# A change to a kernel

A Trainium2 kernel in raw Bass for eight cores. Each change is traced through the code before it is run; then its result is given, and at the end why.

## The reference

~~~python
import jax, jax.numpy as jnp
from jax import lax
import numpy as np
D_MODEL = 1024
BATCH = 8
SEQ = 2048
DEPTH = 1
DEC_BATCH = 128
DEC_SEQ = 1
PAST_LEN = 16384
PAGE_SIZE = 128
EXPAND = 2
D_MIX = EXPAND * D_MODEL
D_POOL = D_MIX // 2
D_RET = D_MIX - D_POOL
POOL_WINDOWS = (2, 4, 8, 16)
N_POOL_GROUPS = len(POOL_WINDOWS)
POOL_GROUP = D_POOL // N_POOL_GROUPS
POOL_BUF = max(POOL_WINDOWS) - 1
N_HEADS = 8
HEAD_DIM = D_RET // N_HEADS
D_IN_PROJ = 2 * D_POOL + 4 * D_RET
N_META = 16
CHUNK = 128
ROPE_BASE = 10000.0
EPS = 1e-6
kernel_name = "hymba_pool_retention_step"
def rms_norm(x, w):
    xf = x.astype(jnp.float32)
    y = xf * lax.rsqrt(jnp.mean(xf * xf, axis=-1, keepdims=True) + EPS)
    return (y * w.astype(jnp.float32)).astype(x.dtype)
def retention_log_decay():
    return jnp.log(1.0 - 2.0 ** (-5.0 - jnp.arange(N_HEADS, dtype=jnp.float32)))
def rotary(x, pos):
    half = HEAD_DIM // 2
    inv = ROPE_BASE ** (-jnp.arange(half, dtype=jnp.float32) / half)
    ang = pos.astype(jnp.float32)[:, None] * inv[None, :]
    cos, sin = jnp.cos(ang), jnp.sin(ang)
    x1, x2 = x[..., :half], x[..., half:]
    return jnp.concatenate([x1 * cos - x2 * sin, x1 * sin + x2 * cos], axis=-1)
def split_heads(t):
    b, L, _ = t.shape
    return t.reshape(b, L, N_HEADS, HEAD_DIM).transpose(0, 2, 1, 3)
def layer_inputs(h, norm_w, w_in, pos):
    hn = rms_norm(h, norm_w)
    proj = hn @ w_in
    o1 = D_POOL
    o2 = 2 * D_POOL
    o3 = o2 + D_RET
    o4 = o3 + D_RET
    o5 = o4 + D_RET
    u, gp, q, k, v, gr = jnp.split(proj, [o1, o2, o3, o4, o5], axis=-1)
    q = rotary(split_heads(q).astype(jnp.float32), pos)
    k = rotary(split_heads(k).astype(jnp.float32), pos) * (HEAD_DIM ** -0.5)
    v = split_heads(v).astype(jnp.float32)
    return u, gp, q, k, v, gr
def pool_mixer(u, buf, pos, w_grp, scale):
    b, L, _ = u.shape
    ext = jnp.concatenate([buf, u], axis=1).astype(jnp.float32)
    c = jnp.concatenate([jnp.zeros((b, 1, D_POOL), jnp.float32), jnp.cumsum(ext, axis=1)], axis=1)
    end = c[:, POOL_BUF + 1:]
    parts = []
    for g, w in enumerate(POOL_WINDOWS):
        sl = slice(g * POOL_GROUP, (g + 1) * POOL_GROUP)
        start = c[:, POOL_BUF + 1 - w: POOL_BUF + 1 - w + L, sl]
        cnt = jnp.minimum(pos + 1, w).astype(jnp.float32)[None, :, None]
        parts.append((end[..., sl] - start) / cnt)
    pooled = jnp.concatenate(parts, axis=-1) - u.astype(jnp.float32)
    pooled = pooled.reshape(b, L, N_POOL_GROUPS, POOL_GROUP)
    mixed = jnp.einsum("blgc,gcd->blgd", pooled, w_grp.astype(jnp.float32)).reshape(b, L, D_POOL)
    mixed = mixed * scale.astype(jnp.float32)
    return mixed.astype(u.dtype), ext[:, -POOL_BUF:].astype(u.dtype)
def retention_block(S, q, k, v, log_g):
    L = q.shape[2]
    idx = jnp.arange(L, dtype=jnp.float32)
    diff = idx[:, None] - idx[None, :]
    dmask = jnp.where(diff >= 0, jnp.exp(log_g[:, None, None] * jnp.maximum(diff, 0.0)), 0.0)
    scores = jnp.einsum("bhld,bhmd->bhlm", q, k) * dmask[None]
    inner = jnp.einsum("bhlm,bhmv->bhlv", scores, v)
    q_dec = q * jnp.exp(log_g[:, None] * (idx[None, :] + 1.0))[None, :, :, None]
    cross = jnp.einsum("bhld,bhdv->bhlv", q_dec, S)
    k_dec = k * jnp.exp(log_g[:, None] * (L - 1.0 - idx[None, :]))[None, :, :, None]
    S_new = jnp.exp(log_g * L)[None, :, None, None] * S + jnp.einsum("bhld,bhlv->bhdv", k_dec, v)
    return S_new, inner + cross
def retention_prompt(q, k, v, log_g):
    b, h, L, d = q.shape
    S0 = jnp.zeros((b, h, d, d), jnp.float32)
    S, o_meta = retention_block(S0, q[:, :, :N_META], k[:, :, :N_META], v[:, :, :N_META], log_g)
    n_chunks = (L - N_META) // CHUNK
    def to_chunks(t):
        return t[:, :, N_META:].reshape(b, h, n_chunks, CHUNK, d).transpose(2, 0, 1, 3, 4)
    def step(s, xs):
        return retention_block(s, xs[0], xs[1], xs[2], log_g)
    S, o_chunks = lax.scan(step, S, (to_chunks(q), to_chunks(k), to_chunks(v)))
    o_rest = o_chunks.transpose(1, 2, 0, 3, 4).reshape(b, h, n_chunks * CHUNK, d)
    return S, jnp.concatenate([o_meta, o_rest], axis=2)
def merge_branches(pool_o, gp, ret_o, gr, ret_norm_w, w_out):
    b, h, L, d = ret_o.shape
    rn = ret_o * lax.rsqrt(jnp.mean(ret_o * ret_o, axis=-1, keepdims=True) + EPS)
    rn = rn.transpose(0, 2, 1, 3).reshape(b, L, D_RET) * ret_norm_w.astype(jnp.float32)
    ret_y = (rn * jax.nn.silu(gr.astype(jnp.float32))).astype(pool_o.dtype)
    pool_y = pool_o * jax.nn.silu(gp)
    return jnp.concatenate([pool_y, ret_y], axis=-1) @ w_out
def setup_inputs(seed: int = 0) -> dict:
    key = jax.random.key(seed)
    ks = jax.random.split(key, 12)
    f32 = jnp.float32
    nrm = jax.random.normal
    return {
        "x_prompt": nrm(ks[0], (BATCH, SEQ, D_MODEL), f32),
        "x_sample": nrm(ks[1], (DEC_BATCH, DEC_SEQ, D_MODEL), f32),
        "state_ret": nrm(ks[2], (DEPTH, DEC_BATCH, N_HEADS, HEAD_DIM, HEAD_DIM), f32),
        "state_pool": nrm(ks[3], (DEPTH, DEC_BATCH, POOL_BUF, D_POOL), f32),
        "meta_tokens": nrm(ks[4], (N_META, D_MODEL), f32),
        "norm_w": 1.0 + 0.1 * nrm(ks[5], (DEPTH, D_MODEL), f32),
        "w_in": nrm(ks[6], (DEPTH, D_MODEL, D_IN_PROJ), f32) * D_MODEL ** -0.5,
        "w_pool": nrm(ks[7], (DEPTH, N_POOL_GROUPS, POOL_GROUP, POOL_GROUP), f32) * POOL_GROUP ** -0.5,
        "pool_scale": 1.0 + 0.1 * nrm(ks[8], (DEPTH, D_POOL), f32),
        "ret_norm_w": 1.0 + 0.1 * nrm(ks[9], (DEPTH, D_RET), f32),
        "w_out": nrm(ks[10], (DEPTH, D_MIX, D_MODEL), f32) * D_MIX ** -0.5,
        "final_norm_w": 1.0 + 0.1 * nrm(ks[11], (D_MODEL,), f32),
    }
def reference(x_prompt, x_sample, state_ret, state_pool, meta_tokens, norm_w, w_in, w_pool,
              pool_scale, ret_norm_w, w_out, final_norm_w):
    log_g = retention_log_decay()
    b_p = x_prompt.shape[0]
    meta = jnp.broadcast_to(meta_tokens.astype(x_prompt.dtype)[None], (b_p, N_META, D_MODEL))
    h_p = jnp.concatenate([meta, x_prompt], axis=1)
    pos_p = jnp.arange(h_p.shape[1], dtype=jnp.int32)
    h_s = x_sample
    pos_s = PAST_LEN + jnp.arange(x_sample.shape[1], dtype=jnp.int32)
    ret_p, ret_s, buf_p_list, buf_s_list = [], [], [], []
    for l in range(DEPTH):
        u, gp, q, k, v, gr = layer_inputs(h_p, norm_w[l], w_in[l], pos_p)
        buf0 = jnp.zeros((b_p, POOL_BUF, D_POOL), u.dtype)
        pool_o, buf_p = pool_mixer(u, buf0, pos_p, w_pool[l], pool_scale[l])
        S_p, ret_o = retention_prompt(q, k, v, log_g)
        h_p = h_p + merge_branches(pool_o, gp, ret_o, gr, ret_norm_w[l], w_out[l])
        u, gp, q, k, v, gr = layer_inputs(h_s, norm_w[l], w_in[l], pos_s)
        pool_o, buf_s = pool_mixer(u, state_pool[l].astype(u.dtype), pos_s, w_pool[l], pool_scale[l])
        S_s, ret_o = retention_block(state_ret[l].astype(jnp.float32), q, k, v, log_g)
        h_s = h_s + merge_branches(pool_o, gp, ret_o, gr, ret_norm_w[l], w_out[l])
        ret_p.append(S_p)
        ret_s.append(S_s)
        buf_p_list.append(buf_p)
        buf_s_list.append(buf_s)
    y_prompt = rms_norm(h_p, final_norm_w)[:, N_META:]
    y_sample = rms_norm(h_s, final_norm_w)
    ret_state_prompt = jnp.stack(ret_p, axis=0).astype(state_ret.dtype)
    ret_state_sample = jnp.stack(ret_s, axis=0).astype(state_ret.dtype)
    pool_buf_prompt = jnp.stack(buf_p_list, axis=0).astype(state_pool.dtype)
    pool_buf_sample = jnp.stack(buf_s_list, axis=0).astype(state_pool.dtype)
    return (y_prompt, y_sample, ret_state_prompt, ret_state_sample, pool_buf_prompt, pool_buf_sample)
~~~

## The kernel

This version passes the check below. Parts that the changes do not touch are left out, as marked.

~~~python
from contextlib import ExitStack
import numpy as np
import concourse.bass as bass
import concourse.mybir as mybir
from concourse.bass_utils import run_bass_kernel_spmd
F32 = mybir.dt.float32
BF16 = mybir.dt.bfloat16
ALU = mybir.AluOpType
AF = mybir.ActivationFunctionType
D = 1024
NH = 8
HD = 128
SEQ = 2048
NMETA = 16
NS = 16
PAST = 16384
EPS = 1e-6
NT = SEQ // 128
ENGS = ["pe", "act", "dve", "pool", "sp"]
WINS = (2, 4, 8, 16)
GAM = [1.0 - 2.0 ** (-5.0 - h) for h in range(NH)]
class Bank:
    def __init__(self):
        self.i = None
        self.users = []
class Task:
    def __init__(self, eng, fn, reads, writes, sem, cost, size, bias):
        self.eng, self.fn, self.reads, self.writes = eng, fn, list(reads), list(writes)
        self.sem, self.cost, self.size, self.bias = sem, cost, size, bias
        self.pre, self.suc = set(), set()
        self.queue, self.qsuc = None, []
class Prog:
# ... lines 33 to 43 left out
    def sb(self, name, shape, dt):
        return self.stack.enter_context(self.nc.sbuf_tensor(name, list(shape), dt))
    def ps(self, name, shape, dt):
        return self.stack.enter_context(self.nc.psum_tensor(name, list(shape), dt))
    def op(self, eng, fn, reads=(), writes=(), sem=None, cost=0.2, size=0, bias=0.0, queue=None):
        t = Task(eng, fn, reads, writes, sem, cost, size, bias)
        if queue is not None:
            t.queue = self.heads.get(queue)
            self.heads[queue] = t
        self.tasks.append(t)
        return t
    def graph(self):
        lw, rd = {}, {}
        for t in self.tasks:
# ... lines 58 to 60 left out
            for b in t.writes:
                if b in lw:
                    t.pre.add(lw[b])
                for r in rd.get(b, ()):
                    t.pre.add(r)
            t.pre.discard(t)
# ... lines 67 to 74 left out
        for i, t in enumerate(self.tasks):
            t.i = i
            for p in t.pre:
                p.suc.add(t)
            if t.queue is not None:
                t.queue.qsuc.append(t)
    def lag(self, p, t):
        if p.size:
            return 2.0 + p.size / HBM
        if p.eng == "pe":
            return 0.06 if t.eng == "pe" else 0.25
        return 0.07
    def outside(self, b):
# ... lines 88 to 94 left out
        while todo:
# ... lines 96 to 98 left out
            inner.add(t)
            if t is not first:
                todo.extend(p for p in t.pre if p in down)
        return {p for t in inner if t is not first for p in t.pre} - inner
    def schedule(self):
        self.graph()
# ... lines 105 to 109 left out
        for t in tasks:
            t.takes = None
            for b in t.writes:
                if isinstance(b, Bank) and b.users[0] is t:
                    t.takes = b
                    need[t] = self.outside(b)
        left = {t: len(t.pre) + (t.queue is not None) for t in tasks}
        est = {t: 0.0 for t in tasks}
        ready = {e: set() for e in ENGS}
# ... lines 119 to 121 left out
        free = {e: 0.0 for e in ENGS}
        wire = {"sp": 0.0, "pool": 0.0}
        done = set()
        order = []
        def bank_at(t):
            best = None
            for i in range(8):
                o = owner[i]
                if o is None:
                    at = 0.0
                elif all(u in done for u in o.users):
                    at = max(u.end for u in o.users) + 0.07
                else:
                    continue
                if best is None or at < best[0]:
                    best = (at, i)
            return best
        while len(done) < len(tasks):
            pick = None
            for e in ENGS:
# ... lines 142 to 144 left out
                for t in ready[e]:
                    s = max(est[t], free[e])
                    if t.takes is not None:
                        if not need[t] <= done:
                            continue
                        ba = bank_at(t)
                        if ba is None:
                            continue
                        s = max(s, ba[0])
# ... lines 154 to 157 left out
                s, t = max((c for c in cand if c[0] <= lo + SLACK[e]), key=lambda c: (c[1].rank, -c[1].i))
                if pick is None or s < pick[0]:
                    pick = (s, t)
            s, t = pick
            if t.takes is not None:
                t.takes.i = bank_at(t)[1]
                owner[t.takes.i] = t.takes
# ... lines 165 to 168 left out
            if t.size:
                q = t.eng
                o = "pool" if q == "sp" else "sp"
                at = max(t.end, wire[q])
                both = max(0.0, min(wire[o] - at, 2 * t.size / HBM))
                wire[q] = at + t.size / HBM + both / 2
                if q == "sp":
                    wire[o] += both / 2
                t.end = wire[q] + 1.9
# ... lines 178 to 197 left out
    def place(self, t):
        def name(b):
            return "b%d" % b.i if isinstance(b, Bank) else b
        eng, sem = t.eng, t.sem
        rds, wrs = [name(b) for b in t.reads], [name(b) for b in t.writes]
        semkey = sem or eng
        inc = 16 if sem is not None else 1
        deps = {}
        def add(ev):
            if ev is not None and deps.get(ev[0], 0) < ev[1]:
                deps[ev[0]] = ev[1]
        for b in rds:
            add(self.last_w.get(b))
        for b in wrs:
            add(self.last_w.get(b))
            for ev in self.readers.get(b, ()):
                add(ev)
        if eng == "pool" and sem is None:
            add(("pool", self.cnt.get("pool", 0)))
        w = self.waited[eng]
        for k, v in deps.items():
            if w.get(k, 0) < v:
                self.streams[eng].append(("wait", k, v))
                w[k] = v
        newv = self.cnt.get(semkey, 0) + inc
        self.cnt[semkey] = newv
        self.streams[eng].append(("ins", t.fn, semkey, inc))
# ... lines 225 to 230 left out
    def finish(self):
        for k, v in self.cnt.items():
            if self.waited["sp"].get(k, 0) < v:
                self.streams["sp"].append(("wait", k, v))
                self.waited["sp"][k] = v
    def emit(self):
        nc = self.nc
        for k in self.cnt:
            self.sems[k] = self.stack.enter_context(nc.semaphore("s_" + k))
        block = self.stack.enter_context(nc.Block())
        def run(e, name):
            for item in self.streams[name]:
                if item[0] == "wait":
                    e.wait_ge(self.sems[item[1]], item[2])
                else:
                    _, fn, semkey, inc = item
                    fn(e).then_inc(self.sems[semkey], inc)
        @block.tensor
        def _(e):
            run(e, "pe")
        @block.scalar
        def _(e):
            run(e, "act")
        @block.vector
        def _(e):
            run(e, "dve")
        @block.gpsimd
        def _(e):
            run(e, "pool")
        @block.sync
        def _(e):
            run(e, "sp")
HBM = 320e3
MARGIN = 0.4
SLACK = {"pe": 0.15, "act": 0.1, "dve": 0.1, "pool": 0.05, "sp": 0.05}
def c_pe(n, cols):
    return n * (max(cols / 2400.0, 0.025) + 0.0025)
def c_act(n, cols, ptr=0, acc=0):
    c = 0.186 + cols * 0.000833 + 0.093 * ptr + 0.21 * acc
    return c + (n - 1) * (c - 0.105)
def c_dve(n, cols, rate=1.0, ptr=0):
    c = 0.150 + cols / (960.0 * rate) + 0.06 * ptr
    return c + (n - 1) * (c - 0.075)
class Buf:
    def __init__(self, ap, k):
        self.ap = ap
        self.k = list(k)
TX = 4
WORD = [(10, 11, 6, 7), (8, 9, 4, 5), (2, 3, 0, 1)]
def build_program():
    nc = bass.Bass("TRN2", target_bir_lowering=False)
    def din(name, shape):
        return nc.dram_tensor(name, list(shape), F32, kind="ExternalInput").ap()
    def dout(name, shape):
        return nc.dram_tensor(name, list(shape), F32, kind="ExternalOutput").ap()
    x = din("x", [SEQ, D])
    meta = din("meta", [NMETA, D])
    xs = din("xs", [NS, D])
    S_in = din("S_in", [NH, HD, NS, HD])
    pool_in = din("pool_in", [NS * 15, D])
    normw_col = din("normw_col", [128, 8])
    w_in = din("w_in", [D, 6 * D])
    w_pool = din("w_pool", [4, 256, 256])
    pool_scale = din("pool_scale", [1, D])
    retw_col = din("retw_col", [128, 8])
    w_out = din("w_out", [2 * D, D])
    finw = din("finw", [1, D])
    c_ident = din("c_ident", [128, 128])
    c_cs = din("c_cs", [NT + 1, 128, 128])
    c_dec = din("c_dec", [128, 32])
    c_mask = din("c_mask", [128, 128])
    c_band = din("c_band", [128, 640])
    c_csel = din("c_csel", [128, 192])
    y = dout("y", [SEQ, D])
    ys = dout("ys", [NS, D])
    Sp = dout("Sp", [NH, HD, HD])
    Ss = dout("Ss", [NH, HD, NS, HD])
    pbp = dout("pbp", [15, D])
    pbs = dout("pbs", [NS, 15, D])
    P = Prog(nc)
    TM = 48
# ... lines 312 to 322 left out
    csb = [P.sb("cs%d" % i, [128, 128], F32) for i in range(4)]
    xA_t = P.sb("xA", [128, D], F32)
    xr_t = P.sb("xr", [128, D], F32)
    F0_t = P.sb("F0", [128, D], F32)
    F1_t = P.sb("F1", [128, 512], F32)
    hn_t = P.sb("hn", [128, D], BF16)
    W0 = P.sb("W0", [128, D], BF16)
    pl_t = W0
    hnT_t = P.sb("hnTs", [128, 2 * D], BF16)
    u_t = P.sb("us", [128, 2 * D], BF16)
# ... lines 333 to 354 left out
    rs_r = P.sb("rs_r", [128, 8], F32)
    ss_f = P.sb("ss_f", [128, 1], F32)
    rs_f = P.sb("rs_f", [128, 1], F32)
    ss_s = P.sb("ss_s", [128, 1], F32)
    rs_s = P.sb("rs_s", [128, 1], F32)
    pp = P.ps("pp", [128, 4096], F32)
    ppb = pp[:].bitcast(BF16)
    def bk(b):
        return pp[:, b.i * 512:(b.i + 1) * 512]
    def bkb(b):
        return ppb[:, b.i * 1024:(b.i + 1) * 1024]
    def wo(i):
        return Buf(w_out_bf[:, i, :], ["wo%d" % i, "wo%db" % i])
    def wof(i):
        return Buf(w_out_bf[:, i, :].bitcast(F32), ["wo%d" % i, "wo%db" % i])
    def wof2(i):
        return Buf(w_out_bf[:, i:i + 2, :].rearrange("p a b -> p (a b)").bitcast(F32),
                   ["wo%d" % i, "wo%db" % i, "wo%d" % (i + 1), "wo%db" % (i + 1)])
    def sck(a, n):
        return ["sc%d%s" % (i, z) for i in range(a, a + n) for z in ("", "h")]
    def sc(a, n):
        return Buf(scr[:, a * 512:(a + n) * 512], sck(a, n))
    def scy(a):
        return Buf(scr[:, a * 512:(a + 4) * 512], sck(a, 4))
    def scf(a, n):
        return Buf(scr[:, a * 512:(a + n) * 512].bitcast(F32), sck(a, n))
    xA = Buf(xA_t[:, :], ["xA", "xAs", "xAm", "xAh"])
    xr = Buf(xr_t[:, :], ["xr0", "xr1", "xr2", "xr3"])
    xrb = xr_t[:].bitcast(BF16)
    F0h = [Buf(F0_t[:, 0:512], ["f0a"]), Buf(F0_t[:, 512:1024], ["f0b"])]
    F1 = Buf(F1_t[:, :], ["f1"])
    Fsets = ([(F0h[0], F1), (wof(12), wof(13)), (wof(14), wof(15))], [(F0h[0], F1), (F0h[1], F1)])
    Fmode, fr = [0], [0]
    def nextF():
        fs = Fsets[Fmode[0]]
        fr[0] += 1
        return fs[fr[0] % len(fs)]
    WOK = ["wo%d%s" % (i, z) for i in range(16) for z in ("", "b")]
    yTk = ["yT%d" % i for i in range(8)]
    hnb = Buf(hn_t[:, :], ["hn"])
    ryb = Buf(ry_t[:, :], ["ryA", "ryB"])
    hnT = {0: Buf(xrb[:, 1024:1024 + 8 * TM], ["xr2"]), 3: Buf(xrb[:, 0:1024], ["xr0", "xr1"]),
           1: Buf(hnT_t[:, 0:D], ["hnT0"]), 2: Buf(hnT_t[:, D:2 * D], ["hnT1"])}
    for t in range(4, NT + 1):
        hnT[t] = Buf(hnT_t[:, (t % 2) * D:(t % 2 + 1) * D], ["hnT%d" % (t % 2)])
    uB = {0: Buf(uM_t[:, :], ["uMA", "uMB"])}
    plB = {}
    for t in range(1, NT + 1):
        uB[t] = Buf(u_t[:, (t % 2) * D:(t % 2 + 1) * D], ["u%dA" % (t % 2), "u%dB" % (t % 2)])
        plB[t] = wo(15) if t <= 3 else Buf(pl_t[:, :], ["W0A", "W0B"])
    qdb = Buf(qd_t[:, :], ["qdA", "qdB"])
    kdB = {0: Buf(kdM_t[:, :], ["kdMA", "kdMB"])}
    vB = {0: Buf(vM_t[:, :], ["vMA", "vMB"])}
    GB = {}
    sgB = {}
    yTB = {}
    for t in range(1, NT + 1):
        if t <= 3:
            o = 4 * (t - 1)
            GB[t], kdB[t], vB[t] = wo(o), wo(o + 1), wo(o + 2)
            sgB[t] = wo(11 + t)
            yTB[t] = (Buf(yT_t[:, :], yTk), scy(0), scy(4))[t - 1]
        else:
            GB[t], vB[t] = Buf(G_t[:, :], ["GA", "GB"]), Buf(v_t[:, :], ["vA", "vB"])
            sgB[t] = Buf(sgp_t[:, :], ["sgA", "sgB"])
            kdB[t] = Buf(kd_t[:, :], ["kdA", "kdB"])
            yTB[t] = Buf(yT_t[:, :], yTk)
    csB = {t: Buf(csb[t % 4][:, :], ["cs%d" % (t % 4)]) for t in range(NT + 1)}
    Sinb = [scf(2 * i, 2) for i in range(3)]
    Sbf = sc(6, 1)
    jks = Buf(hn_t[:, :], ["hn"])
    jk = ryb
    Rh = sc(7, 1)
    uniq = [0]
    def dma(eng, out, in_, reads, writes, nbytes, sem=None, bias=0.0, queue=None):
        if sem is None:
            uniq[0] += 1
            sem = "d_u%d" % uniq[0]
        return P.op(eng, lambda e: e.dma_start(out=out, in_=in_), reads=reads, writes=writes, sem=sem,
                    cost=0.9 if eng == "pool" else 0.5, size=nbytes, bias=bias, queue=queue)
    def tT(t):
        return 128 if t else TM
    w_in_v = w_in.rearrange("(kc p) n -> p kc n", p=128)
    w_out_v = w_out.rearrange("(kc p) n -> p kc n", p=128)
    def load_w(blk):
        dma("pool", w_in_bf[:, :, blk * 512:(blk + 1) * 512], w_in_v[:, :, blk * 512:(blk + 1) * 512],
            [], ["win%d" % blk], 1 << 21, queue="w")
    def load_w_out(b):
        dma("pool", w_out_bf[:, b * 4:(b + 1) * 4, :], w_out_v[:, b * 4:(b + 1) * 4, :],
            [], ["wo%d%s" % (i, z) for i in range(4 * b, 4 * b + 4) for z in ("", "b")], 1 << 21, queue="w")
    def fold_w(blk):
        def f(e):
            r = None
            for kc in range(8):
                w = w_in_bf[:, kc, blk * 512:(blk + 1) * 512]
                r = e.tensor_scalar(out=w, in0=w, scalar1=normw[:, kc:kc + 1], scalar2=None, op0=ALU.mult)
            return r
        P.op("dve", f, reads=["normw", "win%d" % blk], writes=["win%d" % blk], cost=c_dve(8, 512, 4))
    def fold_w_out():
        for a in (8, 12):
            def f(e, a=a):
                r = None
                for kc in range(a, a + 4):
                    w = w_out_bf[:, kc, :]
                    r = e.tensor_scalar(out=w, in0=w, scalar1=retwc[:, kc - 8:kc - 7], scalar2=None, op0=ALU.mult)
                return r
            P.op("dve", f, reads=["retwc"] + WOK[2 * a:2 * a + 8], writes=WOK[2 * a:2 * a + 8], cost=c_dve(4, D, 4))
    def rstd(ss, rs, c0, n, r0, r1, inv_n, ssk, rsk):
        P.op("dve", lambda e: e.tensor_scalar(out=rs[r0:r1, c0:c0 + n], in0=ss[r0:r1, c0:c0 + n], scalar1=inv_n,
                                              scalar2=EPS, op0=ALU.mult, op1=ALU.add), reads=[ssk], writes=[rsk],
             cost=0.17)
        P.op("pool", lambda e: e.tensor_tensor(out=rs[r0:r1, c0:c0 + n], in0=rs[r0:r1, c0:c0 + n],
                                               in1=nh[r0:r1, 0:n], op=ALU.pow), reads=[rsk, "nh"], writes=[rsk],
             cost=0.45 + 0.13 * n)
    def load_x(t, dst):
        dma("sp", dst.ap, x[(t - 1) * 128:t * 128, :], [], dst.k, 1 << 19, "d_xA" if dst is xA else None)
    def load_cs(t):
        T = tT(t)
        dma("sp", csB[t].ap[:T, :], c_cs[t, 0:T, :], [], csB[t].k, 1 << 16, "d_cs%d" % (t % 4))
    def A1(t, xb, hb):
        T = tT(t)
        c = t % 4
        P.op("act", lambda e: e.activation(out=hb.ap[:T, :], in_=xb.ap[:T, :], func=AF.Square,
                                           accum_out=ss_x[:T, c:c + 1]), reads=xb.k, writes=hb.k + ["ss_x%d" % c],
             cost=c_act(1, D, acc=1))
        rstd(ss_x, rs_x, c, 1, 0, T, 1.0 / D, "ss_x%d" % c, "rs_x%d" % c)
        P.op("dve", lambda e: e.tensor_scalar(out=hb.ap[:T, :], in0=xb.ap[:T, :], scalar1=rs_x[:T, c:c + 1],
                                              scalar2=None, op0=ALU.mult), reads=xb.k + ["rs_x%d" % c], writes=hb.k,
             cost=0.76)
    def tr_mm(T, src):
        b = Bank()
        def tr(e):
            r = None
            for c in range(8):
                r = e.transpose(out=bkb(b)[:, c * T:(c + 1) * T], in_=src.ap[:T, c * 128:(c + 1) * 128],
                                identity=ident[:T, :T])
            return r
        P.op("pe", tr, reads=src.k + ["ident"], writes=[b], cost=c_pe(8, T))
        return b
    def dtr(src, dst, dk, sem):
        P.op("sp", lambda e: e.dma_start_transpose(out=dst.rearrange("p (c t) -> p c t", c=8), in_=src.ap),
             reads=src.k, writes=dk, sem=sem, cost=0.6, size=1 << 19)
    def A2(t, hb):
        T = tT(t)
        d = hnT[t]
        if t >= TX:
            dtr(hb, d.ap, d.k, "d_th%d" % (t % 2))
            return
        b = tr_mm(T, hb)
        def ev(e):
            r = None
            for kc in range(8):
                r = e.tensor_scalar(out=d.ap[:, kc * T:(kc + 1) * T], in0=bkb(b)[:, kc * T:(kc + 1) * T],
                                    scalar1=normw[:, kc:kc + 1], scalar2=None, op0=ALU.mult)
            return r
        P.op("dve", ev, reads=[b, "normw"], writes=d.k, cost=c_dve(8, T))
    def pj_mm(t, c0):
        T = tT(t)
        h = hnT[t]
        b = Bank()
        def mm(e):
            r = None
            for kc in range(8):
                r = e.matmul(bk(b)[:T, :], lhsT=h.ap[:, kc * T:(kc + 1) * T],
                             rhs=w_in_bf[:, kc, c0:c0 + 512], start=(kc == 0), stop=(kc == 7))
            return r
        P.op("pe", mm, reads=h.k + ["win%d" % (c0 // 512)], writes=[b], cost=c_pe(8, 512))
        return b
    def gp_mm(t, fcs):
        T = tT(t)
        h = hnT[t]
        b = Bank()
        def mm(e):
            r = None
            for i, fc in enumerate(fcs):
                for kc in range(8):
                    r = e.matmul(bk(b)[:, i * T:(i + 1) * T], lhsT=w_in_bf[:, kc, D + fc * 128:D + (fc + 1) * 128],
                                 rhs=h.ap[:, kc * T:(kc + 1) * T], start=(kc == 0), stop=(kc == 7))
            return r
        P.op("pe", mm, reads=h.k + ["win%d" % (2 + fcs[0] // 4)], writes=[b], cost=c_pe(32, T))
        return b
    def act_ev(dst, dk, src, sk, n, func=AF.Copy):
        P.op("act", lambda e: e.activation(out=dst() if callable(dst) else dst, in_=src(), func=func),
             reads=sk, writes=dk, cost=c_act(1, n))
    def rotary(t, which, hh):
        T = tT(t)
        b = pj_mm(t, (2 if which == "q" else 3) * D + hh * 512)
        Fa, Fb = nextF()
        dslot = (0 if t else 2) if which == "q" else (1 if t else 3)
        def ev(e):
            r = None
            for i in range(4):
                h = 4 * hh + i
                r = e.activation(out=Fa.ap[:T, i * 128:(i + 1) * 128], in_=bk(b)[:T, i * 128:(i + 1) * 128],
                                 func=AF.Copy, scale=dec[:T, dslot * 8 + h:dslot * 8 + h + 1])
            return r
        P.op("act", ev, reads=[b, "dec"], writes=Fa.k, cost=c_act(4, 128, ptr=1))
        d = qdb if which == "q" else kdB[t]
        dst, dk = d.ap[:T, hh * 512:(hh + 1) * 512], [d.k[hh]]
        f0 = Fa.ap[:T, :].rearrange("p (h two j) -> p h two j", h=4, two=2)
        f1 = Fb.ap[:T, :].rearrange("p (h two j) -> p h two j", h=4, two=2)
        cs = csB[t]
        cosb = cs.ap[:T, 0:64].unsqueeze(1).unsqueeze(1).broadcast_to([T, 4, 2, 64])
        sinb = cs.ap[:T, 64:128].unsqueeze(1).broadcast_to([T, 4, 64])
        def rot(e):
            e.scalar_tensor_tensor(out=f1[:, :, 0, :], in0=f0[:, :, 1, :], scalar=-1.0, in1=sinb,
                                   op0=ALU.mult, op1=ALU.mult)
            return e.tensor_tensor(out=f1[:, :, 1, :], in0=f0[:, :, 0, :], in1=sinb, op=ALU.mult)
        P.op("dve", rot, reads=Fa.k + cs.k, writes=Fb.k, cost=c_dve(2, 256))
        P.op("dve", lambda e: e.tensor_tensor(out=f0, in0=f0, in1=cosb, op=ALU.mult),
             reads=Fa.k + Fb.k + cs.k, writes=Fa.k, cost=c_dve(1, 512))
        P.op("dve", lambda e: e.tensor_tensor(out=dst, in0=Fa.ap[:T, :], in1=Fb.ap[:T, :], op=ALU.add),
             reads=Fa.k + Fb.k, writes=dk, cost=c_dve(1, 512))
    def p_u(t):
        T = tT(t)
        for hh in range(2):
            b = pj_mm(t, hh * 512)
            sl = slice(hh * 512, (hh + 1) * 512)
            if t in (0, NT):
                R = NS if t == 0 else 128
                Fa, _ = nextF()
                act_ev(Fa.ap[:R, :], Fa.k, lambda b=b: bk(b)[:R, :], [b], 512)
                if t == 0:
                    dma("sp", pbs[:, 14, sl], Fa.ap[0:NS, :], Fa.k, [], 1 << 15)
                else:
                    dma("sp", pbp[:, sl], Fa.ap[113:128, :], Fa.k, [], 1 << 15)
            act_ev(uB[t].ap[:T, sl], [uB[t].k[hh]], lambda b=b: bk(b)[:T, :], [b], 512)
    def p_gp(t):
        T = tT(t)
        for hh in range(2):
            b = gp_mm(t, range(4 * hh, 4 * hh + 4))
            if t:
                act_ev(sgB[t].ap[:, hh * 512:(hh + 1) * 512], [sgB[t].k[hh]], lambda b=b: bk(b), [b], 512, AF.Silu)
            else:
                act_ev(sgps[:, hh * 64:(hh + 1) * 64].rearrange("p (f s) -> p f s", f=4), ["sgps"],
                       lambda b=b: bk(b)[:, 0:4 * T].rearrange("p (f s) -> p f s", f=4)[:, :, 0:NS], [b], 64, AF.Silu)
    def p_v(t):
        T = tT(t)
        for hh in range(2):
            b = pj_mm(t, 4 * D + hh * 512)
            act_ev(vB[t].ap[:T, hh * 512:(hh + 1) * 512], [vB[t].k[hh]], lambda b=b: bk(b)[:T, :], [b], 512)
    def p_gr(t):
        for hh in range(2):
            b = pj_mm(t, 5 * D + hh * 512)
            sl = slice(hh * 512, (hh + 1) * 512)
            if t:
                act_ev(GB[t].ap[:, sl], [GB[t].k[hh]], lambda b=b: bk(b), [b], 512, AF.Silu)
            else:
                act_ev(vM_t[64:64 + NS, sl], ["Gs"], lambda b=b: bk(b)[0:NS, :], [b], 512, AF.Silu)
    qTb = Buf(qT_t[:, :], ["qT"])
    kTb = Buf(kT_t[:, :], ["kT"])
    W0k = ["W0A", "W0B"]
    def tr_to(t, src, dst, sem):
        if t >= TX:
            dtr(src, dst.ap, dst.k, sem)
            return
        b = tr_mm(128, src)
        act_ev(dst.ap, dst.k, lambda: bkb(b), [b], D)
    def att_dS(t):
        kb, vb = kdB[t], vB[t]
# ... lines 615 to 618 left out
            def mm(e, b=b, g=g):
                r = None
                for i in range(4):
                    h = 4 * g + i
                    r = e.matmul(bk(b)[:, i * 128:(i + 1) * 128], lhsT=kb.ap[r0:r1, h * 128:(h + 1) * 128],
                                 rhs=vb.ap[r0:r1, h * 128:(h + 1) * 128], start=True, stop=True)
                return r
# ... lines 626 to 628 left out
    def att(t):
        tr_to(t, qdb, qTb, "d_tq")
        tr_to(t, kdB[t], kTb, "d_tk")
        for g, tag in ((0, "A"), (1, "B")):
# ... lines 633 to 641 left out
            def ev(e, b=b, g=g):
                r = None
                for i in range(4):
                    h = 4 * g + i
                    r = e.scalar_tensor_tensor(out=W0[:, h * 128:(h + 1) * 128], in0=bk(b)[:, i * 128:(i + 1) * 128],
                                               scalar=float(GAM[h] ** -128.0), in1=mask[:, :],
                                               op0=ALU.mult, op1=ALU.mult)
                return r
            P.op("dve", ev, reads=[b, "mask"], writes=["W0" + tag], cost=c_dve(4, 128))
        rb = []
        vb, gb = vB[t], GB[t]
        for g, tag in ((0, "A"), (1, "B")):
            b = Bank()
            def mm(e, b=b, g=g):
                r = None
                for i in range(4):
                    h = 4 * g + i
                    o = bk(b)[:, i * 128:(i + 1) * 128]
                    e.matmul(o, lhsT=W0[:, h * 128:(h + 1) * 128], rhs=vb.ap[:, h * 128:(h + 1) * 128],
                             start=True, stop=False)
                    r = e.matmul(o, lhsT=qTb.ap[:, h * 128:(h + 1) * 128], rhs=S_bf[:, h * 128:(h + 1) * 128],
                                 start=False, stop=True)
                return r
            P.op("pe", mm, reads=["W0" + tag, "S_bf" + tag, vb.k[g]] + qTb.k, writes=[b], cost=c_pe(8, 128))
            rb.append(b)
        for g, b in enumerate(att_dS(t)):
# ... lines 668 to 676 left out
            P.op("dve", upd, reads=[b, "S_f32" + tag], writes=["S_f32" + tag], cost=c_dve(4, 128))
            if t < NT:
                s_copy(g)
        for g, tag in ((0, "A"), (1, "B")):
# ... lines 681 to 698 left out
            P.op("dve", gate, reads=[b, "rs_r" + tag, gb.k[g]], writes=["ry" + tag], cost=c_dve(4, 128, ptr=1))
        if t == NT:
            dma("sp", Sp.rearrange("h d v -> d h v"), S_f32[:].rearrange("p (h v) -> p h v", h=8),
                ["S_f32A", "S_f32B"], [], 1 << 19)
        yb = yTB[t]
        if TX <= t < NT:
            dtr(ryb, yb.ap[:, D:2 * D], yb.k[4:], "d_ty")
        else:
            b = tr_mm(128, ryb)
            act_ev(yb.ap[:, D:2 * D], yb.k[4:], lambda b=b: bkb(b), [b], D)
    def s_copy(g):
        tag = "AB"[g]
        P.op("dve", lambda e: e.tensor_copy(out=S_bf[:, g * 512:(g + 1) * 512], in_=S_f32[:, g * 512:(g + 1) * 512]),
             reads=["S_f32" + tag], writes=["S_bf" + tag], cost=c_dve(1, 512, 2))
    def pool(t):
        ucur, upr = uB[t], uB[t - 1]
        po = 576 if t == 1 else 512
        yb, sg, pl = yTB[t], sgB[t], plB[t]
        for hh in range(2):
            b = Bank()
            def mm(e, b=b, hh=hh):
                r = None
                for jj in range(4):
                    j = 4 * hh + jj
                    g = j // 2
                    e.matmul(bk(b)[:, jj * 128:(jj + 1) * 128], lhsT=ucur.ap[:, j * 128:(j + 1) * 128],
                             rhs=band[:, g * 128:(g + 1) * 128], start=True, stop=False)
                    r = e.matmul(bk(b)[:, jj * 128:jj * 128 + 16], lhsT=upr.ap[:, j * 128:(j + 1) * 128],
                                 rhs=band[:, po + g * 16:po + (g + 1) * 16], start=False, stop=True)
                return r
            P.op("pe", mm, reads=[ucur.k[hh], upr.k[hh], "band"] + (["uM64"] if t == 1 else []), writes=[b], cost=c_pe(4, 128) + c_pe(4, 16))
            P.op("dve", lambda e, b=b, hh=hh: e.tensor_copy(out=pl.ap[:, hh * 512:(hh + 1) * 512], in_=bk(b)),
                 reads=[b], writes=[pl.k[hh]], cost=c_dve(1, 512))
        for hh in range(2):
            b = Bank()
            def mm2(e, b=b, hh=hh):
                r = None
                for gg in range(2):
                    g = 2 * hh + gg
                    for dd in range(2):
                        o = (gg * 2 + dd) * 128
                        for cc in range(2):
                            wc = (g * 2 + cc) * 256 + dd * 128
                            r = e.matmul(bk(b)[:, o:o + 128], lhsT=w_pool_bf[:, wc:wc + 128],
                                         rhs=pl.ap[:, (2 * g + cc) * 128:(2 * g + cc + 1) * 128],
                                         start=(cc == 0), stop=(cc == 1))
                return r
            P.op("pe", mm2, reads=[pl.k[hh], "w_pool_bf"], writes=[b], cost=c_pe(8, 128))
            sl = slice(hh * 512, (hh + 1) * 512)
            P.op("dve", lambda e, b=b, sl=sl: e.tensor_tensor(out=yb.ap[:, sl], in0=bk(b), in1=sg.ap[:, sl], op=ALU.mult),
                 reads=[b, sg.k[hh]], writes=yb.k[2 * hh:2 * hh + 2], cost=c_dve(1, 512))
    def outp(t):
        T = 128 if t else NS
        yap, yk, st = (yTB[t].ap, yTB[t].k, 128) if t else (yTs, ["yTs"], 16)
        xb = xr if 0 < t < NT else xA if t else Buf(F0_t[:, :], ["f0a", "f0a", "f0b", "f0b"])
        xk = xb.k
        sem = "d_xr%d" % (t if t in (0, NT) else 1)
        if t:
            dma("sp", xb.ap, x[(t - 1) * 128:t * 128, :], [], xb.k, 1 << 19, sem)
        else:
            dma("sp", xb.ap[:T, :], xs[:, :], [], xb.k, 1 << 16, sem)
        fin = t == NT
        for nt in range(2):
            b = Bank()
            for half in range(2):
                def mm(e, b=b, nt=nt, half=half):
                    r = None
                    for kc in range(8 * half, 8 * half + 8):
                        r = e.matmul(bk(b)[:T, :], lhsT=yap[:, kc * st:kc * st + T],
                                     rhs=w_out_bf[:, kc, nt * 512:(nt + 1) * 512], start=(kc == 0), stop=(kc == 15))
                    return r
                P.op("pe", mm, reads=(yk[4 * half:4 * half + 4] if t else yk) + WOK[16 * half:16 * half + 16] + [b] * half,
                     writes=[b], cost=c_pe(8, 512))
            sl = slice(nt * 512, (nt + 1) * 512)
            hk = xk[2 * nt:2 * nt + 2]
            P.op("dve", lambda e, b=b, sl=sl: e.tensor_tensor(out=xb.ap[:T, sl], in0=xb.ap[:T, sl], in1=bk(b)[:T, :],
                                                              op=ALU.add), reads=hk + [b], writes=hk, cost=c_dve(1, 512))
            if fin:
                P.op("act", lambda e, nt=nt, sl=sl: e.activation(
                    out=jk.ap[:, sl], in_=xb.ap[:, sl], func=AF.Square, accum_out=ss_x[:, nt:nt + 1]),
                    reads=hk, writes=[jk.k[nt], "ss_x%d" % nt], cost=c_act(1, 512, acc=1))
                if not nt:
                    P.op("dve", lambda e: e.tensor_scalar(
                        out=ss_f[:, :], in0=ss_x[:, 0:1], scalar1=1.0 / D, scalar2=EPS, op0=ALU.mult, op1=ALU.add),
                        reads=["ss_x0"], writes=["ss_f"], cost=0.17)
        if fin:
            P.op("dve", lambda e: e.scalar_tensor_tensor(
                out=rs_f[:, :], in0=ss_x[:, 1:2], scalar=1.0 / D, in1=ss_f[:, :], op0=ALU.mult, op1=ALU.add),
                reads=["ss_x1", "ss_f"], writes=["rs_f"], cost=0.17)
            P.op("pool", lambda e: e.tensor_tensor(out=rs_f[:, :], in0=rs_f[:, :], in1=nh[:, 0:1], op=ALU.pow),
                 reads=["rs_f", "nh"], writes=["rs_f"], cost=0.58)
        else:
            P.op("act", lambda e: e.activation(out=jk.ap[:T, :], in_=xb.ap[:T, :], func=AF.Square,
                                               accum_out=ss_f[:T, :]),
                 reads=xb.k, writes=jk.k + ["ss_f"], cost=c_act(1, D, acc=1))
            rstd(ss_f, rs_f, 0, 1, 0, T, 1.0 / D, "ss_f", "rs_f")
        w = 512 if fin else D
        for c0 in range(0, D, w):
            sl = slice(c0, c0 + w)
            kk = xk[c0 // 256:(c0 + w) // 256]
            P.op("dve", lambda e, sl=sl: e.scalar_tensor_tensor(out=xb.ap[:T, sl], in0=xb.ap[:T, sl], scalar=rs_f[:T, 0:1],
                                                                in1=finw_b[:T, sl], op0=ALU.mult, op1=ALU.mult),
                 reads=kk + ["rs_f", "finw_b"], writes=kk, cost=c_dve(1, w, ptr=1))
            dma("sp", y[(t - 1) * 128:t * 128, sl] if t else ys[:, :], xb.ap[:T, sl], kk, [],
                (w << 9) if t else (1 << 16), "d_y%d" % (c0 // 512 if fin else 2))
    def s_load(s):
        h, qd = s // 4, s % 4
        dma("sp", Sinb[s % 3].ap.rearrange("p (s v) -> p s v", s=4), S_in[h, :, 4 * qd:4 * qd + 4, :], [],
            Sinb[s % 3].k, 1 << 18, "d_sl%d" % (s % 3))
    GR = 64
    def s_head(h):
# ... lines 810 to 812 left out
        for qd in range(4):
# ... lines 814 to 824 left out
            P.op("dve", lambda e, b=b, sb=sb: e.scalar_tensor_tensor(
                out=sb.ap, in0=sb.ap, scalar=float(GAM[h]), in1=bk(b), op0=ALU.mult, op1=ALU.add),
                reads=sb.k + [b], writes=sb.k, cost=c_dve(1, 512))
            dma("sp", Ss[h, :, 4 * qd:4 * qd + 4, :], sb.ap.rearrange("p (s v) -> p s v", s=4), sb.k, [], 1 << 18,
                "d_ss%d" % (s % 3))
            act_ev(Sbf.ap, Sbf.k, lambda sb=sb: sb.ap, sb.k, 512)
# ... lines 831 to 846 left out
    def s_retT():
        b = Bank()
        def tr(e):
            r = None
            for h in range(NH):
                r = e.transpose(out=bkb(b)[:, h * 16:(h + 1) * 16], in_=uM_t[GR:GR + NS, h * 128:(h + 1) * 128],
                                identity=ident[GR:GR + NS, GR:GR + NS])
            return r
        P.op("pe", tr, reads=["uM64", "ident"], writes=[b], cost=0.4)
        P.op("dve", lambda e: e.tensor_copy(out=yTs[:, 128:256], in_=bkb(b)[:, 0:128]),
             reads=[b], writes=["yTs"], cost=c_dve(1, 128))
    spb, sel, pls = sc(0, 4), sc(4, 1), sc(5, 1)
    def s_pool():
        dma("pool", spb.ap[:120, :].rearrange("p (a d) -> p a d", a=2),
            pool_in.rearrange("(a r) d -> r a d", a=2)[:, :, :], [], spb.k, 1 << 20)
        dma("pool", sel.ap[:, 0:192], c_csel[:, :], [], sel.k, 1 << 17)
        dma("sp", pbs[:, 0:14, :], pool_in.rearrange("(s j) d -> s j d", j=15)[:, 1:15, :], spb.k, [], 1 << 20)
        cselv = sel.ap[:, 0:128].rearrange("p (a g s) -> p a g s", a=2, g=4)
        cuv = sel.ap[:, 128:192].rearrange("p (g s) -> p g s", g=4)
        b = Bank()
        def mm1(e):
            r = None
            for j in range(8):
                g = j // 2
                o = bk(b)[:, j * NS:(j + 1) * NS]
                e.matmul(o, lhsT=spb.ap[:120, j * 128:(j + 1) * 128], rhs=cselv[:120, 0, g, :], start=True, stop=False)
                e.matmul(o, lhsT=spb.ap[:120, 1024 + j * 128:1024 + (j + 1) * 128], rhs=cselv[:120, 1, g, :],
                         start=False, stop=False)
                r = e.matmul(o, lhsT=uM_t[0:NS, j * 128:(j + 1) * 128], rhs=cuv[:NS, g, :], start=False, stop=True)
            return r
        P.op("pe", mm1, reads=spb.k + sel.k + uB[0].k, writes=[b], cost=1.0)
        P.op("dve", lambda e: e.tensor_copy(out=pls.ap[:, 0:128], in_=bk(b)[:, 0:128]), reads=[b], writes=pls.k,
             cost=c_dve(1, 128))
        b2 = Bank()
        def mm2(e):
            r = None
            for i2 in range(8):
                g, dd = i2 // 2, i2 % 2
                for cc in range(2):
                    o = (g * 2 + cc) * 256 + dd * 128
                    r = e.matmul(bk(b2)[:, i2 * NS:(i2 + 1) * NS], lhsT=w_pool_bf[:, o:o + 128],
                                 rhs=pls.ap[:, (2 * g + cc) * NS:(2 * g + cc + 1) * NS], start=(cc == 0), stop=(cc == 1))
            return r
        P.op("pe", mm2, reads=pls.k + ["w_pool_bf"], writes=[b2], cost=0.6)
        P.op("dve", lambda e: e.tensor_tensor(out=yTs[:, 0:128], in0=bk(b2)[:, 0:128], in1=sgps[:, :], op=ALU.mult),
             reads=[b2, "sgps"], writes=["yTs"], cost=c_dve(1, 128))
    stage = {0: xA, 1: wof2(2), 2: wof2(6), 3: wof2(10)}
    P.op("dve", lambda e: e.memset(xA_t[0:TM, :], 0.0), writes=xA.k, cost=1.2)
    P.op("dve", lambda e: e.memset(nh[:], -0.5), writes=["nh"])
    P.op("dve", lambda e: e.memset(uM_t[:, :], 0.0), writes=uB[0].k + ["uM64"], cost=1.2)
    P.op("dve", lambda e: e.memset(Qm[:, :], 0.0), writes=["Qm"], cost=0.4)
    P.op("act", lambda e: e.activation(out=ss_s[:, :], in_=nh[:, 0:1], func=AF.Square), reads=["nh"], writes=["ss_s"],
         cost=1.5, bias=1e5)
    dma("pool", ident[:], c_ident[:, :], [], ["ident"], 1 << 16, queue="w")
    load_x(1, stage[1])
    dma("sp", xA_t[0:NS, :], xs[:, :], [], ["xAs"], 1 << 16)
    dma("sp", xA_t[32:32 + NMETA, :], meta[:, :], [], ["xAm"], 1 << 16)
    dma("sp", normw[:], normw_col[:, :], [], ["normw"], 1 << 12)
    load_x(2, stage[2])
    load_x(3, stage[3])
    dma("sp", dec[:], c_dec[:, :], [], ["dec"], 1 << 14)
    for t in range(4):
        load_cs(t)
    dma("sp", retwc[:], retw_col[:, :], [], ["retwc"], 1 << 12)
    hbufs = [hnb, ryb, qdb, Buf(W0[:, :], W0k)]
    order0 = (1, 0, 2, 3)
    for b in WORD[0]:
        load_w(b)
    dma("pool", mask[:], c_mask[:, :], [], ["mask"], 1 << 16, queue="w")
    for b in WORD[1]:
        load_w(b)
    dma("pool", band[:], c_band[:, :], [], ["band"], 1 << 18, queue="w")
    for b in WORD[2]:
        load_w(b)
    dma("sp", scr[:, :].bitcast(F32).rearrange("p (g cc d) -> p g cc d", g=4, cc=2),
        w_pool.rearrange("g (cc p) d -> p g cc d", p=128), ["win4"], sc(0, 8).k, 1 << 20, queue="late")
    dma("sp", yT_t[:].bitcast(F32), pool_scale[0:1, :].broadcast_to([128, D]), ["win4"], yTk, 1 << 19, queue="late")
    dma("sp", finw_b[:], finw[0:1, :].broadcast_to([128, D]), ["win1"], ["finw_b"], 1 << 19, queue="late")
    for i, t in enumerate(order0):
        A1(t, stage[t], hbufs[i])
        A2(t, hbufs[i])
    P.op("dve", lambda e: e.tensor_tensor(
        out=w_pool_bf[:].rearrange("p (g cc d) -> p g cc d", g=4, cc=2),
        in0=scr[:, :].bitcast(F32).rearrange("p (g cc d) -> p g cc d", g=4, cc=2),
        in1=yT_t[:].bitcast(F32).rearrange("p (g d) -> p g d", g=4).unsqueeze(2).broadcast_to([128, 4, 2, 256]),
        op=ALU.mult), reads=sc(0, 8).k + yTk, writes=["w_pool_bf"], cost=2.3)
    for t in order0:
        p_gr(t)
    for t in order0:
        for hh in range(2):
            rotary(t, "k", hh)
    for t in order0:
        p_v(t)
    for g, b in enumerate(att_dS(0)):
        P.op("dve", lambda e, b=b, g=g: e.tensor_copy(out=S_f32[:, g * 512:(g + 1) * 512], in_=bk(b)),
             reads=[b], writes=["S_f32" + "AB"[g]], cost=c_dve(1, 512))
        s_copy(g)
    for hh in range(2):
        rotary(1, "q", hh)
    att(1)
    for hh in range(2):
        rotary(0, "q", hh)
    bq = tr_mm(TM, qdb)
    P.op("act", lambda e: e.activation(
        out=qTs[:, :].rearrange("p (h s) -> p h s", h=8),
        in_=bkb(bq)[:, 0:8 * TM].rearrange("p (h s) -> p h s", h=8)[:, :, 0:NS], func=AF.Copy),
        reads=[bq], writes=["qTs"], cost=0.3)
    for t in (2, 3):
        for hh in range(2):
            rotary(t, "q", hh)
        att(t)
    load_w_out(0)
    load_w_out(1)
    load_w_out(2)
    Fmode[0] = 1
    for t in order0:
        p_gp(t)
    p_u(0)
    for t in (1, 2, 3):
        p_u(t)
        pool(t)
    load_w_out(3)
    for ws in WORD:
        for blk in ws:
            fold_w(blk)
    fold_w_out()
    load_x(4, xA)
    def head(t):
        load_cs(t)
        A1(t, xA, hnb)
        if t + 1 <= NT:
            load_x(t + 1, xA)
        A2(t, hnb)
    def proj(t):
        p_u(t)
        for hh in range(2):
            rotary(t, "q", hh)
        for hh in range(2):
            rotary(t, "k", hh)
        p_v(t)
        p_gr(t)
        p_gp(t)
    head(4)
    head(5)
    proj(4)
    for t in (1, 2, 3):
        outp(t)
    s_pool()
    for t in range(4, NT + 1):
        if t + 2 <= NT:
            head(t + 2)
        att(t)
        pool(t)
        if t + 1 <= NT:
            proj(t + 1)
        if 5 <= t < 5 + NH:
            s_head(t - 5)
        if t == 5 + NH:
            s_retT()
        if t == NT:
            outp(0)
        outp(t)
    P.schedule()
    P.finish()
    P.emit()
    P.stack.close()
    return nc
def _constants():
    c = {}
    c["c_ident"] = np.eye(128, dtype=np.float32)
    half = HD // 2
    inv = 10000.0 ** (-np.arange(half, dtype=np.float64) / half)
    pos = np.zeros((NT + 1, 128), np.float64)
    pos[0, 0:NS] = PAST
    pos[0, 32:32 + NMETA] = np.arange(NMETA)
    for t in range(1, NT + 1):
        pos[t] = NMETA + (t - 1) * 128 + np.arange(128)
    ang = (pos.astype(np.float32)[:, :, None] * inv.astype(np.float32)[None, None, :]).astype(np.float32).astype(np.float64)
    cs = np.zeros((NT + 1, 128, 128), np.float32)
    cs[:, :, 0:64] = np.cos(ang)
    cs[:, :, 64:128] = np.sin(ang)
    c["c_cs"] = cs
    g = np.array(GAM, np.float64)
    l = np.arange(128, dtype=np.float64)[:, None]
    sc = HD ** -0.5
    dec = np.zeros((128, 4, 8), np.float64)
    dec[:, 0, :] = g[None, :] ** (l + 1.0)
    dec[:, 1, :] = g[None, :] ** (127.0 - l) * sc
    dec[:, 2, :] = 1.0
    dec[:, 3, :] = sc
    dec[32:32 + NMETA, 3, :] = g[None, :] ** (15.0 - l[:NMETA]) * sc
# ... lines 1038 to 1063 left out
_CACHE = {}
def kernel(x_prompt, x_sample, state_ret, state_pool, meta_tokens, norm_w, w_in, w_pool,
# ... lines 1066 to 1093 left out
    R = res.results
# ... lines 1095 to 1102 left out
~~~

## The check

Each version is built for the chip and then run in the instruction-level simulator with its race detector on. The run must end, and the outputs must be finite and agree with the reference within bounds. A version can fail by a data race, a semaphore race, a deadlock, NaN or inf, wrong values, a read of memory that it has not written, or a refusal by the build. The simulator fills memory that was never written with NaN and refuses most reads of bytes that still belong to an earlier tile.

## Change 1, to the kernel above

~~~diff
--- before.py
+++ after.py
@@ -276,6 +276,7 @@
         self.ap = ap
         self.k = list(k)
 TX = 4
+NG = 4
 WORD = [(10, 11, 6, 7), (8, 9, 4, 5), (2, 3, 0, 1)]
 def build_program():
     nc = bass.Bass("TRN2", target_bir_lowering=False)
@@ -395,7 +396,8 @@
     ryb = Buf(ry_t[:, :], ["ryA", "ryB"])
     hnT = {0: Buf(xrb[:, 1024:1024 + 8 * TM], ["xr2"]), 3: Buf(xrb[:, 0:1024], ["xr0", "xr1"]),
            1: Buf(hnT_t[:, 0:D], ["hnT0"]), 2: Buf(hnT_t[:, D:2 * D], ["hnT1"])}
-    for t in range(4, NT + 1):
+    hnT[4] = Buf(F0_t[:, 512:1024].bitcast(BF16), ["f0b"])
+    for t in range(5, NT + 1):
         hnT[t] = Buf(hnT_t[:, (t % 2) * D:(t % 2 + 1) * D], ["hnT%d" % (t % 2)])
     uB = {0: Buf(uM_t[:, :], ["uMA", "uMB"])}
     plB = {}
@@ -420,6 +422,7 @@
             kdB[t] = Buf(kd_t[:, :], ["kdA", "kdB"])
             yTB[t] = Buf(yT_t[:, :], yTk)
     csB = {t: Buf(csb[t % 4][:, :], ["cs%d" % (t % 4)]) for t in range(NT + 1)}
+    csB[0] = Buf(xr_t[:, 768:896], ["xr3"])
     Sinb = [scf(2 * i, 2) for i in range(3)]
     Sbf = sc(6, 1)
     jks = Buf(hn_t[:, :], ["hn"])
@@ -466,11 +469,11 @@
         P.op("pool", lambda e: e.tensor_tensor(out=rs[r0:r1, c0:c0 + n], in0=rs[r0:r1, c0:c0 + n],
                                                in1=nh[r0:r1, 0:n], op=ALU.pow), reads=[rsk, "nh"], writes=[rsk],
              cost=0.45 + 0.13 * n)
-    def load_x(t, dst):
-        dma("sp", dst.ap, x[(t - 1) * 128:t * 128, :], [], dst.k, 1 << 19, "d_xA" if dst is xA else None)
+    def load_x(t, dst, after=()):
+        dma("sp", dst.ap, x[(t - 1) * 128:t * 128, :], after, dst.k, 1 << 19, "d_xA" if dst is xA else None)
     def load_cs(t):
         T = tT(t)
-        dma("sp", csB[t].ap[:T, :], c_cs[t, 0:T, :], [], csB[t].k, 1 << 16, "d_cs%d" % (t % 4))
+        dma("sp", csB[t].ap[:T, :], c_cs[t, 0:T, :], [], csB[t].k, 1 << 16, "d_cs%d" % (t % 4 if t else 4))
     def A1(t, xb, hb):
         T = tT(t)
         c = t % 4
@@ -497,7 +500,7 @@
     def A2(t, hb):
         T = tT(t)
         d = hnT[t]
-        if t >= TX:
+        if t > NG:
             dtr(hb, d.ap, d.k, "d_th%d" % (t % 2))
             return
         b = tr_mm(T, hb)
@@ -902,14 +905,14 @@
     dma("sp", xA_t[0:NS, :], xs[:, :], [], ["xAs"], 1 << 16)
     dma("sp", xA_t[32:32 + NMETA, :], meta[:, :], [], ["xAm"], 1 << 16)
     dma("sp", normw[:], normw_col[:, :], [], ["normw"], 1 << 12)
-    load_x(2, stage[2])
-    load_x(3, stage[3])
+    load_x(2, stage[2], stage[1].k)
+    load_x(3, stage[3], stage[2].k)
     dma("sp", dec[:], c_dec[:, :], [], ["dec"], 1 << 14)
-    for t in range(4):
+    for t in range(5):
         load_cs(t)
     dma("sp", retwc[:], retw_col[:, :], [], ["retwc"], 1 << 12)
-    hbufs = [hnb, ryb, qdb, Buf(W0[:, :], W0k)]
-    order0 = (1, 0, 2, 3)
+    hbufs = [hnb, ryb, qdb, Buf(W0[:, :], W0k), sgB[4]]
+    order0 = (1, 0, 2, 3, 4)
     for b in WORD[0]:
         load_w(b)
     dma("pool", mask[:], c_mask[:, :], [], ["mask"], 1 << 16, queue="w")
@@ -923,7 +926,9 @@
     dma("sp", yT_t[:].bitcast(F32), pool_scale[0:1, :].broadcast_to([128, D]), ["win4"], yTk, 1 << 19, queue="late")
     dma("sp", finw_b[:], finw[0:1, :].broadcast_to([128, D]), ["win1"], ["finw_b"], 1 << 19, queue="late")
     for i, t in enumerate(order0):
-        A1(t, stage[t], hbufs[i])
+        if t == 4:
+            load_x(4, xA)
+        A1(t, stage.get(t, xA), hbufs[i])
         A2(t, hbufs[i])
     P.op("dve", lambda e: e.tensor_tensor(
         out=w_pool_bf[:].rearrange("p (g cc d) -> p g cc d", g=4, cc=2),
@@ -955,6 +960,8 @@
         for hh in range(2):
             rotary(t, "q", hh)
         att(t)
+    for hh in range(2):
+        rotary(4, "q", hh)
     load_w_out(0)
     load_w_out(1)
     load_w_out(2)
@@ -965,12 +972,13 @@
     for t in (1, 2, 3):
         p_u(t)
         pool(t)
+    p_u(4)
     load_w_out(3)
     for ws in WORD:
         for blk in ws:
             fold_w(blk)
     fold_w_out()
-    load_x(4, xA)
+    load_x(5, xA)
     def head(t):
         load_cs(t)
         A1(t, xA, hnb)
@@ -986,12 +994,9 @@
         p_v(t)
         p_gr(t)
         p_gp(t)
-    head(4)
     head(5)
-    proj(4)
     for t in (1, 2, 3):
         outp(t)
-    s_pool()
     for t in range(4, NT + 1):
         if t + 2 <= NT:
             head(t + 2)
@@ -1003,6 +1008,7 @@
             s_head(t - 5)
         if t == 5 + NH:
             s_retT()
+            s_pool()
         if t == NT:
             outp(0)
         outp(t)
~~~

### Trace

1. The hunks, in order.
 - `NG = 4` is a new threshold.
 - `hnT[4]` moves from half of `hnT_t` to `F0_t[:, 512:1024]` viewed as BF16, key `f0b`.
 - `csB[0]` moves to `xr_t[:, 768:896]`, key `xr3`.
 - `load_x` gains `after`, used as reads. `load_cs(0)` uses semaphore `d_cs4`.
 - `A2` takes the PE transpose for `t <= 4`.
 - `load_x(2)` and `load_x(3)` read the earlier stage's keys. `load_cs` runs for 0 to 4.
 - `hbufs` gains `sgB[4]`, and `order0` gains 4. `load_x(4, xA)` moves into the A1 loop.
 - `rotary(4, "q", hh)` and `p_u(4)` are added to the prologue.
 - `load_x(5, xA)` replaces `load_x(4, xA)`; `head(4)` and `proj(4)` go.
 - `s_pool()` moves behind `s_retT()` at t = 13.

2. Is every part of the removed `proj(4)` replaced? It did u, q, k, v, gr and gp. The `order0` loops now run `p_gr(4)`, `rotary(4, "k", hh)`, `p_v(4)` and `p_gp(4)`, and the two added calls give q and u. Nothing is lost. The destinations are `G_t`, `kd_t`, `v_t`, `sgp_t`, `qd_t` and half 0 of `u_t`. That half held `uB[2]`, last read by `pool(3)`, which is recorded before `p_u(4)`; the key `u0A`/`u0B` orders them. `qdb` is written for block 4 after `att(3)` has recorded its reads.

3. Is the norm weight applied once to block 4? `A2` with t = 4 goes through `ev`, which multiplies by `normw`. All block-4 projections are recorded before `fold_w`, whose write of `win%d` waits for their reads. Once only, so this agrees. Block 5 and later use `dtr` with folded weights.

4. Block 4 statistics: c = 4 % 4 = 0, shared with block 0. `ss_x0` and `rs_x0` are keyed, and A1(0) has recorded its last read before A1(4) writes. `load_x(4, xA)` writes all four `xA` keys, after A1(0) has read them. `d_xA` then counts 16 for block 4 and 32 for block 5, the second load waiting for A1(4)'s reads. No increments overlap.

5. Does `csB[0]` collide inside `xr_t`? `hnT[3]` takes BF16 columns 0 to 1023, which is fp32 0 to 511. `hnT[0]` takes BF16 1024 to 1407, fp32 512 to 703. `csB[0]` takes fp32 768 to 895, in `xr3`. They are disjoint, and `outp(1)` writes `xr0` to `xr3` only after the recorded readers. `csB[4]` now has `csb[0]` alone with `d_cs0` until block 8. Clean.

6. The moved `s_pool()`: it uses `sc(0, 4)`, `sc(4, 1)` and `sc(5, 1)`, whose keys the state loads also use, so the graph orders it after the earlier users. It reads rows 0 to 15 of `uM_t` under `uB[0].k`; `s_retT` reads rows 64 to 79 under `uM64`. `yTs` columns 0 to 127 are written before `outp(0)` at t = 16. Parts of `s_head` are left out; nothing printed contradicts this order.

7. Who else writes `f0b` while `hnT[4]` lives? The readers of `hnT[4]`, in recording order, are `p_gr(4)`, both `rotary(4, ...)` pairs, `p_v(4)`, `p_gp(4)` and last `p_u(4)`. In mode 0, `Fsets[0]` holds `(F0h[0], F1)`, the `wo12`/`wo13` pair and the `wo14`/`wo15` pair; `F0h[1]` is absent, so all rotations up to `rotary(4, "q", hh)` spare it.

8. Then `Fmode[0] = 1` is set, before `p_gp` and `p_u(0)`. `Fsets[1]` is `[(F0h[0], F1), (F0h[1], F1)]`. `p_u(0)` takes the branch `if t in (0, NT)` and calls `nextF()` once for each hh. Each call increments `fr[0]` and picks `fr[0] % 2`; two successive calls give one even and one odd index whatever the start. So exactly one of them returns `Fa = F0h[1]`, key `f0b`, and `act_ev(Fa.ap[:R, :], ...)` with R = 16 writes fp32 values to partitions 0 to 15 of `F0_t[:, 512:1024]`.

9. Does the key order save the contents? `p_gp(4)` is recorded first, so the write waits for it. `p_u(4)` is recorded after `p_u(0)` and after the loop over 1, 2, 3; its read of `f0b` therefore follows the activation as a normal read after write. The order is enforced, so there is no race, but `p_u(4)` reads the overwritten bytes on every schedule. No line rebuilds `hnT[4]` in between: `A2(4)` runs once.

10. What does `p_u(4)` read? 16 partitions by 512 fp32 words, seen as 16 by 1024 BF16 numbers. The upper half of each word is a plausible number; the lower half is the low mantissa bits of an fp32 sum. The PSUM page of the Trainium skill gives fp32 as the matmul output on this chip, and the ScalarE page gives FP32 compute, so these low bits are effectively arbitrary. A BF16 pattern with all eight exponent bits set is inf or NaN, about one in 256. Among 8192 low halves, some 32 are expected. The rows are sample tokens, nonzero, so the low bits are not all zero.

11. Following it on: `pj_mm(4, ...)` uses `h.ap[:, kc*T:(kc+1)*T]` as lhsT, so a NaN or inf at one column spoils that token's whole row of 512 outputs for both halves. `uB[4]` gets it, and `pool(4)` contracts over tokens with `band`, where even a zero coefficient times inf or NaN gives NaN. The pooled columns, `yTB[4]` and `y` then carry NaN; `pool(5)` reads `uB[4]` too, under the previous-block band.

12. Weighing. The block-4 statistics, the cosine table, the moved pool stage and the semaphores hold up on the printed lines. The overwrite of `hnT[4]` by `p_u(0)` is certain and ordered, so no race report precedes it, and the bytes were written, so no uninitialised read is reported. The forecast is non-finite values in block 4 of the pool branch, with merely wrong values as the alternative if no low half happens to form such a pattern.

Verdict before the run: it produces NaN or inf (chance of passing: 4 in 100).

### Result

The version produced NaN or inf.

~~~text
NonfiniteError: F0 has 2 nan elements, 0.01220703125%
~~~

## Trying a fix

Steps 8 to 10 found it. `F0` is the tensor behind `hnT[4]`; 2 NaN at 0.0122% make 16384 elements, one 128 by 128 BF16 `lhsT` slice in `pj_mm(4, ...)`. The sample staging of `p_u(0)` must stay off `f0b` until `p_u(4)` has read it.

~~~diff
--- before.py
+++ after.py
@@ -576,5 +576,5 @@
             if t in (0, NT):
                 R = NS if t == 0 else 128
-                Fa, _ = nextF()
+                Fa = nextF()[0] if t else (F0h[0], F1)[hh]
                 act_ev(Fa.ap[:R, :], Fa.k, lambda b=b: bk(b)[:R, :], [b], 512)
                 if t == 0:
~~~

`p_u(0)` now stages its halves in `f0a` and `f1`, both keyed and 512 words wide, so nothing printed writes `f0b` between `A2(4)` and `p_u(4)`. Skipping two `nextF()` calls keeps the parity of `fr[0]`, so later rotations choose as before, after the recorded reads. No space or semaphore is added. What remains is a second fault that the NaN hid, perhaps around the moved `s_pool()` and the left-out lines of `s_head`; the printed keys order that move. Chance of passing: 86 in 100.

The patched version passed the check.

The run confirms that moving the sample staging of `p_u(0)` off `f0b` clears the NaN, and it shows no second fault. The patched version was not run on a chip. The patch cures the fault and keeps the whole change. Its price is that the half with hh = 1 now waits for the earlier users of `f1`. Another way, not run here, would be to record `p_u(0)` before `Fmode[0] = 1`, ahead of the `p_gp` loop.

## Why change 1 failed

The rule comes from the code: a key orders accesses but does not preserve contents still needed. Before the change `hnT[4]` lay in `hnT_t`, which `nextF()` never hands out, and `F0h[1]` served only as scratch until block 0's `outp`. On a chip the same ordered overwrite would corrupt block 4 (not run).

The trace in hindsight. Step 8 decided it, with steps 9 and 10. Its parity argument can be sharpened: the prologue rotations raise `fr[0]` to 20, so it is the call for hh = 0 that returns `F0h[1]`.

Step 7 lists readers "in recording order" as "both `rotary(4, ...)` pairs, `p_v(4)`"; the q pair is recorded after `p_v(4)`, before `p_gp(4)`. The finding does not depend on it.

Step 10's counts hold. One slice has 16 × 64 = 1024 low halves, about 4 non-finite patterns expected, consistent with the 2 reported.

The result settles step 12's doubt whether such a pattern forms. The report comes at the operand, before the pool branch that step 12 pointed at. Step 6 rested partly on left-out `s_head` lines; the patched version passed with `s_pool()` in its new place.

To carry over. When an operand is parked in a buffer that a rotating scratch helper also hands out, list every helper call between its write and its last read; a shared key orders the overwrite without preventing it.
